# A change to a kernel

A Trainium2 kernel in Tile. Each change is traced through the code before it is run; then its result is given, and at the end why.

## The inputs

From the reference program:

~~~python
D_MODEL = 1024
BATCH = 1
SEQ = 1024
DEPTH = 2
GLA_HEADS = 4
GLA_DK = 64
GLA_DV = 128
GLA_GATE_RANK = 16
GLA_TAU = 16.0
GLA_CHUNK = 64
MLA_HEADS = 4
MLA_NOPE = 128
MLA_ROPE = 64
MLA_V = 128
MLA_Q_RANK = 256
MLA_KV_RANK = 128
ROPE_THETA = 10000.0
ATTN_BLOCK = 128
D_GLA = GLA_HEADS * GLA_DV
D_MLA = MLA_HEADS * MLA_V
D_MIX = D_GLA + D_MLA
D_FF = 4 * D_MODEL
N_MOD = 6
RMS_EPS = 1e-6
IN_SIZES = (GLA_HEADS * GLA_DK, GLA_HEADS * GLA_DK, D_GLA, D_GLA, GLA_GATE_RANK,
            MLA_Q_RANK, MLA_KV_RANK, MLA_ROPE)
D_IN = sum(IN_SIZES)
DEPTH_2 = 1
CHUNK = 64
EPS = 1e-6
D_MIX_2 = D_MODEL
HEAD_DIM = 64
A_WIDTH = 3 * D_MIX_2 // 8
A_HEADS = A_WIDTH // HEAD_DIM
A_BLOCK = 128
B_WIDTH = 3 * D_MIX_2 // 8
B_HEADS = B_WIDTH // HEAD_DIM
CONV_WIDTH = 4
LRU_C = 8.0
C_WIDTH = D_MIX_2 - A_WIDTH - B_WIDTH
C_GROUP_DIM = 16
C_GROUPS = C_WIDTH // C_GROUP_DIM
C_STATE = 64
OFF_A_U = 0
OFF_A_V = OFF_A_U + A_WIDTH
OFF_B_X = OFF_A_V + A_WIDTH
N_GROUPS = 4
TOP_K = 2
def setup_inputs(seed=0):
    out = dict(first_inputs(seed))
    for name, value in second_inputs(seed + 1).items():
        if name != "x":
            out[name + "_2"] = value
    return out
def setup_inputs(seed=0):
    import zlib
    import numpy as np
    out = dict(_drawn_inputs(seed))
    spreads = {}
    factors = {'gla_out_norm': 5.075,
     'q_a_norm': 8.0,
     'kv_a_norm': 7.131,
     'q_norm_nope': 8.0,
     'k_norm_nope': 8.0,
     'q_norm_rope': 8.0,
     'k_norm_rope': 8.0,
     'norm_mix_g_2': 4.18,
     'a_v_norm_g_2': 8.0,
     'a_spatial_b_2': 8.0,
     'b_conv_b_2': 4.822,
     'b_rg_b_2': 8.0,
     'b_ig_b_2': 8.0,
     'c_a_re_2': 8.0,
     'c_glu_b_2': 8.0,
     'mix_out_norm_g_2': 5.119,
     'norm_ffn_g_2': 4.619,
     'router_group_b_2': 7.712,
     'router_expert_b_2': 23.343,
     'final_norm_g_2': 8.302}
    for name, (base, spread) in spreads.items():
        noise = np.random.default_rng([zlib.crc32(name.encode()), seed]).standard_normal(out[name].shape)
        drawn = base * np.exp(spread * noise) if base else spread * noise
        out[name] = jnp.asarray(drawn.astype(out[name].dtype))
    for name, factor in factors.items():
        out[name] = (out[name] * factor).astype(out[name].dtype)
    return out
~~~

## The kernel

This version passes the check below. Parts that the changes do not touch are left out, as marked.

~~~python
import numpy as np
from contextlib import ExitStack
import concourse.bass as bass
import concourse.tile as tile
from concourse import mybir
F32 = mybir.dt.float32
F32R = mybir.dt.float32r
I32 = mybir.dt.int32
AF = mybir.ActivationFunctionType
OP = mybir.AluOpType
AX = mybir.AxisListType
PSUM = bass.MemoryType.PSUM
DRAM = bass.MemoryType.DRAM
D = 1024
S = 1024
HALF = 512
EPS = 1e-6
NT = 8
NA, NB_ = 2, 1
LAG1, LAG2 = 1, 3
GLA_LEVELS = (64, 32, 16, 8, 4, 2, 1)
def host_constants():
# ... lines 23 to 28 left out
        same = (p[:, None] // (2 * m)) == (p[None, :] // (2 * m))
# ... lines 30 to 41 left out
    c["k_freq"] = np.tile(inv, 4).astype(np.float32)[:, None]
    return c
class Base:
    def __init__(self, nc, tc, ctx, I):
        self.nc, self.tc, self.ctx, self.I = nc, tc, ctx, I
        e = ctx.enter_context
        self.cp = e(tc.tile_pool(name="cp", bufs=1))
        self.sb = e(tc.tile_pool(name="sb", bufs=1))
        self.pp = e(tc.tile_pool(name="pp", bufs=1, space=PSUM))
        self.dr = e(tc.tile_pool(name="dr", bufs=1, space=DRAM))
        self.cnt = {"X": 8, "Y": 8, "Z": 8, "M": 8, "e": 1, "t2": 4, "tg": 7, "a2": 4, "rl": 3, "bt": 4, "wr": 2, "wh": 2, "wl": 2}
        self.pcnt = {"ps": 4, "pS": 3, "pO": 1}
        self.R = ("X", "Y", "Z", "M")
        self.uid = 0
        self.tab, self.tab_ins = None, []
    def nm(self, s):
        self.uid += 1
        return f"{s}_{self.uid}"
    def pg(self, tag, shape=(128, 1024), dt=F32):
        return self.sb.tile(list(shape), dt, tag=tag, name=self.nm(tag), bufs=self.cnt[tag])
    def t2(self, tag="t2", shape=(128, 512), dt=F32):
        return self.pg(tag, shape, dt)
    def ps(self, tag="ps", shape=(128, 512), dt=F32):
        return self.pp.tile(list(shape), dt, tag=tag, name=self.nm(tag), bufs=self.pcnt[tag])
    def small(self, tag, shape, dt=F32, bufs=4):
        return self.sb.tile(list(shape), dt, tag=tag, name=self.nm(tag), bufs=bufs)
    def const(self, name, shape, dt=F32):
        return self.cp.tile(list(shape), dt, tag=name, name=name)
    def load_const(self, name, src, shape, dt=F32, eng=None):
        t = self.const(name, shape, dt)
        (eng or self.nc.scalar).dma_start(t, src)
        return t
    def mm(self, out, lhsT, rhs, start=True, stop=True):
        self.nc.tensor.matmul(out, lhsT, rhs, start=start, stop=stop)
    def mm3(self, out, terms):
        n = len(terms)
        for i, (wh, wl, xh, xl) in enumerate(terms):
            self.mm(out, wh, xh, start=(i == 0), stop=False)
            self.mm(out, wh, xl, start=False, stop=False)
            self.mm(out, wl, xh, start=False, stop=(i == n - 1))
    def table(self, name):
        with ExitStack() as st:
            for i in self.tab_ins:
                st.enter_context(self.tc.issue_after(i))
            self.tab = self.nc.scalar.preload_act_table_set(name).ins
        self.tab_ins = []
    def act(self, *a, **k):
        if self.tab is None:
            r = self.nc.scalar.activation(*a, **k)
            self.tab_ins = self.tab_ins[-7:] + [r.ins]
            return r
        with self.tc.issue_after(self.tab):
            r = self.nc.scalar.activation(*a, **k)
        self.tab_ins.append(r.ins)
        return r
    def split(self, src, hi, lo):
        self.nc.scalar.activation(hi, src, AF.Copy)
        self.nc.vector.tensor_sub(lo, src, hi)
    def wpage(self, pieces, a, b, eng=None):
        raw = self.pg("wr", (128, a, b))
        for sel, src in pieces:
            self.last_w = (eng or self.nc.sync).dma_start(sel(raw) if sel else raw, src)
        hi, lo = self.pg("wh", (128, a, b), F32R), self.pg("wl", (128, a, b), F32R)
        self.split(raw, hi, lo)
        return hi, lo
    def wcols(self, w, c0, n=128):
        k = w.shape[0] // 128
        return self.wpage([(None, w[:, c0:c0 + n].rearrange("(k p) c -> p k c", p=128))], k, n)
    def rinv(self, psum, n, out, u=None):
        nc = self.nc
        if u is not None:
            self.act(u, psum, AF.Ln, scale=1.0 / n, bias=self.eps)
            self.act(u, u, AF.Exp, scale=-0.5)
            nc.scalar.activation(out, u, AF.Square)
            nc.vector.scalar_tensor_tensor(out, psum, n * EPS, out, op0=OP.add, op1=OP.mult)
            nc.vector.tensor_scalar(out, out, -0.5 / n, 1.5, op0=OP.mult, op1=OP.add)
            nc.vector.tensor_mul(out, out, u)
            return
        self.act(out, psum, AF.Ln, scale=1.0 / n, bias=self.eps)
        self.act(out, out, AF.Exp, scale=-0.5)
    def setup_consts(self):
        nc = self.nc
        I = self.I
        self.ident = self.load_const("ident", I["k_ident"], (128, 128))
        self.ones = self.const("ones", (128, 128))
        nc.vector.memset(self.ones, 1.0)
        self.eps = self.const("eps", (128, 1))
        nc.vector.memset(self.eps, EPS)
        self.one = self.ones[:, 0:1]
    def sigmoid_(self, out, x):
        self.act(out, x, AF.Exp, scale=-1.0)
        self.act(out, out, AF.Ln, bias=self.one)
        self.act(out, out, AF.Exp, scale=-1.0)
class Block1(Base):
    def setup_block1(self):
# ... lines 137 to 139 left out
        for a in range(2):
            for r in range(2):
                rs = slice(64 * r, 64 * r + 64)
                nc.vector.memset(self.hmask[rs, a:a + 1], 1.0 if a == r else 0.0)
                nc.vector.memset(self.hbias[rs, a:a + 1], 0.0 if a == r else -1e4)
        self.xd = [self.dr.tile([128, 1024], F32, tag=f"xd{i}", name=f"xd{i}") for i in range(NT)]
        self.sgd = [self.dr.tile([128, 1024], F32, tag=f"sgd{i}", name=f"sgd{i}") for i in range(4)]
        self.god = [self.dr.tile([128, 1024], F32, tag=f"god{i}", name=f"god{i}") for i in range(4)]
        self.lc = [{"mod": self.const(f"mod{l}", (128, 48))} for l in range(2)]
    def load_block1(self):
        nc, I = self.nc, self.I
# ... lines 151 to 172 left out
    def cond(self):
        nc, I = self.nc, self.I
        c = self.const("c", (128, 8))
        nc.scalar.dma_start(c, I["c"][0].rearrange("(k p) -> p k", p=128))
        self.cnd = self.const("cnd", (128, 8))
        self.silu_ins = nc.scalar.activation(self.cnd, c, AF.Silu)
    def ada_bias(self, l):
        nc = self.nc
        br = self.t2("rl", (48, 128))
        nc.scalar.dma_start(br, self.I["b_ada"][l].rearrange("(k p) -> k p", p=128))
        p = self.ps("pO")
        nc.tensor.transpose(p[:, 0:48], br, self.ident[0:48, 0:48])
        nc.vector.tensor_copy(self.lc[l]["mod"], p[:, 0:48])
    def ada_steps(self, l, js, tags=("wr",)):
        nc, I = self.nc, self.I
        mod = self.lc[l]["mod"]
        for j in js:
            p = self.ps("pO")
            for q in range(2):
                c0 = j * 1024 + q * 512
                acc = self.t2("rl")
                for k4 in range(4):
                    raw = self.pg(tags[k4 % len(tags)], (128, 2, 512))
                    nc.sync.dma_start(raw, I["w_ada"][l, k4 * 256:k4 * 256 + 256, c0:c0 + 512].rearrange("(k p) c -> p k c", p=128))
                    for i in range(2):
                        kt = 2 * k4 + i
                        c = self.cnd[:, kt:kt + 1]
                        if kt == 0:
                            nc.vector.tensor_scalar_mul(acc, raw[:, i, :], c)
                        else:
                            nc.vector.scalar_tensor_tensor(acc, raw[:, i, :], c, acc, op0=OP.mult, op1=OP.add)
                    yield
                for i in range(4):
                    self.mm(p[:, 4 * q + i:4 * q + i + 1], acc[:, 128 * i:128 * i + 128], self.one)
            m = mod[:, 8 * j:8 * j + 8]
            nc.vector.scalar_tensor_tensor(m, p[:, 0:8], 1.0 if j in (1, 4) else 0.0, m, op0=OP.add, op1=OP.add)
    def modc(self, l, j, kt):
        return self.lc[l]["mod"][:, 8 * j + kt:8 * j + kt + 1]
    def load_x(self):
        nc, I = self.nc, self.I
        x = I["x"][0]
        self.x = [self.pg(self.R[0]) for _ in range(NT)]
        for hf in range(2):
            rows = []
            for i in range(4):
                r = self.pg(self.R[3])
                t = hf * 4 + i
                nc.scalar.dma_start(r, x[t * 128:t * 128 + 128, :])
                rows.append(r)
            for kt in range(NT):
                p = self.ps()
                for i in range(4):
                    nc.tensor.transpose(p[:, 128 * i:128 * i + 128], rows[i][:, kt * 128:kt * 128 + 128], self.ident)
                dst = self.x[kt][:, hf * HALF:hf * HALF + HALF]
                if kt % 2:
                    nc.vector.tensor_copy(dst, p)
                else:
                    nc.scalar.activation(dst, p, AF.Copy)
                self.x_done(kt, hf, False)
            self.norm_half(hf, *self.adaptive(0, 0))
        with self.tc.issue_after(self.last_lo.ins):
            for kt in range(NT):
                nc.gpsimd.dma_start(self.xd[kt], self.x[kt])
    def x_done(self, kt, hf, spill):
        nc = self.nc
        x = self.x[kt][:, hf * HALF:hf * HALF + HALF]
        if spill:
            nc.gpsimd.dma_start(self.xd[kt][:, hf * HALF:hf * HALF + HALF], x)
        if kt == 0:
            self.sq = [self.t2("bt")]
            nc.scalar.activation(self.sq[0], x, AF.Square)
            return
        sq = self.t2()
        nc.scalar.activation(sq, x, AF.Square)
        if kt < NT - 1:
            nc.vector.tensor_add(self.sq[0], self.sq[0], sq)
        else:
            self.sq.append(sq)
    def norm_half(self, hf, s1, sh):
        nc = self.nc
        hs = slice(hf * HALF, hf * HALF + HALF)
        p = self.ps("pO")
        for i, t in enumerate(self.sq):
            self.mm(p, self.ones, t, start=(i == 0), stop=(i == 1))
        r = self.t2()
        self.rinv(p, D, r)
        if hf == 0:
            self.h = [None, None]
        self.h[hf] = []
        for kt in range(NT):
            pg = self.pg(self.R[1 + hf], dt=F32R)
            hi, lo = pg[:, 0:HALF], pg[:, HALF:]
            a = self.t2()
            nc.vector.scalar_tensor_tensor(a, self.x[kt][:, hs], s1(kt), r, op0=OP.mult, op1=OP.mult)
            if sh is None:
                nc.scalar.activation(hi, a, AF.Copy)
                (nc.gpsimd if kt % 2 else nc.vector).tensor_sub(lo, a, hi)
            elif kt % 2:
                nc.scalar.activation(a, a, AF.Identity, bias=sh(kt))
                nc.scalar.activation(hi, a, AF.Copy)
                self.last_lo = nc.gpsimd.tensor_sub(lo, a, hi)
            else:
                nc.scalar.activation(hi, a, AF.Identity, bias=sh(kt))
                nc.vector.scalar_tensor_tensor(lo, a, sh(kt), hi, op0=OP.add, op1=OP.subtract)
            self.h[hf].append((hi, lo))
    def adaptive(self, l, j):
        return lambda kt: self.modc(l, j + 1, kt), lambda kt: self.modc(l, j, kt)
    def rope_tables(self):
        nc, I = self.nc, self.I
        Z = self.R[2]
        pi = self.pg(Z, dt=I32)
        nc.gpsimd.dma_start(pi, I["positions"].to_broadcast([128, 1024]))
        fr = self.load_const("freq", I["k_freq"], (128, 1), eng=nc.gpsimd)
        ang = self.pg(Z)
        nc.vector.tensor_copy(ang, pi)
        nc.vector.tensor_scalar_mul(ang, ang, fr)
        k = self.pg(Z)
        magic = 12582912.0
        nc.vector.tensor_scalar_mul(k, ang, float(np.float32(1.0 / (2 * np.pi))))
        nc.vector.tensor_scalar_add(k, k, magic)
        nc.vector.tensor_scalar_add(k, k, -magic)
        c1 = 6.28125
        c2 = float(np.float32(np.round((2 * np.pi - c1) * 2 ** 22) / 2 ** 22))
        c3 = float(np.float32(2 * np.pi - c1 - c2))
        self.two_pi = (c1, c2, c3)
        for c in self.two_pi:
            nc.vector.scalar_tensor_tensor(ang, k, -c, ang, op0=OP.mult, op1=OP.add)
        pic = float(np.float32(3.1415925))
        nc.vector.tensor_scalar(ang, ang, -pic, pic, op0=OP.max, op1=OP.min)
        sn = self.pg(Z)
        cs = self.pg(Z)
        hp = self.hp = self.const("hp", (128, 1))
        nc.vector.memset(hp, float(np.float32(np.pi / 2)))
        nc.scalar.activation(sn, ang, AF.Sin)
        nc.scalar.activation(k, ang, AF.Abs)
        last = nc.scalar.activation(cs, k, AF.Sin, scale=-1.0, bias=hp)
        self.snd = self.dr.tile([128, 1024], F32, tag="snd", name="snd")
        self.csd = self.dr.tile([128, 1024], F32, tag="csd", name="csd")
        nc.gpsimd.dma_start(self.snd, sn)
        nc.gpsimd.dma_start(self.csd, cs)
        with self.tc.issue_after(last.ins):
            with self.tc.issue_after(self.silu_ins.ins):
                nc.scalar.preload_act_table_set("natural_log_exp_and_others")
    def proj(self, page, hf, p, m=128):
        wh, wl = page
        self.mm3(p, [(wh[:, kt, :m], wl[:, kt, :m], *self.h[hf][kt]) for kt in range(NT)])
    def weave(self, *streams):
        streams = list(streams)
        while streams:
            for st in list(streams):
                for _ in range(st[1]):
                    if next(st[0], self) is self:
                        streams.remove(st)
                        break
    def mixer(self, l, side=None):
        nc, I = self.nc, self.I
        X, H0, H1, W = self.R
        lc = self.lc[l]
        w = I["w_in"][l]
        HS = [slice(0, HALF), slice(HALF, S)]
        def aside(n):
            if side is not None:
                for _ in range(n):
                    with self.tc.issue_after(self.last_w.ins):
                        next(side, None)
        wk = w.rearrange("(k p) c -> p k c", p=128)
        tga = [None, None]
        raw = [[None, None] for _ in range(3)]
        def low_units(hf):
            pa = self.wpage([(lambda r: r[:, :, 0:64], wk[:, :, 1936:2000]),
                             (lambda r: r[:, :, 64:80], wk[:, :, 1536:1552])], 8, 80)
            p = self.ps()
            self.proj(pa, hf, p[0:80, :], 80)
            tga[hf] = self.t2("tg")
            nc.scalar.activation(tga[hf][0:80, :], p[0:80, :], AF.Copy)
            yield
            for i, c0 in enumerate((1552, 1680, 1808)):
                page = self.wcols(w, c0)
                p = self.ps()
                self.proj(page, hf, p)
                raw[i][hf] = self.t2("tg")
                nc.vector.tensor_copy(raw[i][hf], p)
                aside(1)
                yield
        gq = [self.pg(X) for _ in range(2)]
        gk = [self.pg(X) for _ in range(2)]
        ready = set()
        def qk_units(T):
            for dst, c00, sc in ((gq, 0, 0.125), (gk, 256, 1.0)):
                page = self.wcols(w, c00 + 128 * T)
                for hf in range(2):
                    p = self.ps()
                    self.proj(page, hf, p)
                    nc.scalar.activation(dst[T][:, HS[hf]], p, AF.Copy, scale=sc)
                    aside(1)
                    yield
            ready.add(("qk", T))
# ... lines 370 to 389 left out
        def decays(hf):
            wg = self.t2("rl", (128, 256))
            nc.gpsimd.dma_start(wg[64:80], I["w_gate_up"][l])
            for T in range(2):
                p = self.ps("pS")
                self.mm(p, wg[64:80, 128 * T:128 * T + 128], tga[hf][64:80, :])
                z = self.t2()
                nc.scalar.activation(z, p, AF.Identity, bias=lc["bg"][:, T:T + 1])
                e = self.t2()
                nc.scalar.activation(e, z, AF.Abs)
                nc.scalar.activation(e, e, AF.Exp, scale=-1.0)
                nc.scalar.activation(e, e, AF.Ln, bias=self.one)
                nc.vector.scalar_tensor_tensor(e, z, 0.0, e, op0=OP.min, op1=OP.subtract)
                b = self.t2("bt")
                for c in range(4):
                    cc = slice(128 * c, 128 * c + 128)
                    nc.vector.tensor_tensor_scan(b[:, cc], self.ones, e[:, cc], 0.0, op0=OP.mult, op1=OP.add)
                bt[T][hf] = b
                yield
        wq = I["w_q_up"][l].rearrange("(k p) (h c) -> p k h c", p=128, c=192)
        def pe_units():
            ppe = self.wpage([(lambda r, k=k: r[:, k, :].rearrange("p (h c) -> p h c", c=64), wq[:, k, :, 128:192]) for k in range(2)], 2, 256)
            for hf in range(2):
# ... lines 413 to 415 left out
                for i in range(2):
                    cc = slice(128 * i, 128 * i + 128)
                    p = self.ps()
                    self.mm3(p, [(ppe[0][:, k, cc], ppe[1][:, k, cc], mqh[k][:, HS[hf]], mql[k][:, HS[hf]]) for k in range(2)])
# ... lines 420 to 422 left out
        def ropes():
            while "pe" not in ready:
                yield
            for hf in range(2):
                cs = self.t2("rl")
                sn = self.t2("rl")
                nc.gpsimd.dma_start(cs, self.csd[:, HS[hf]])
                nc.gpsimd.dma_start(sn, self.snd[:, HS[hf]])
                for page, gain in ((kpe, lc["kr"]), (qpe[0], lc["qr"]), (qpe[1], lc["qr"])):
                    t = page[:, HS[hf]]
# ... lines 433 to 438 left out
                    self.mm(p, self.rot, t)
                    nc.vector.tensor_mul(u, p, sn)
                    nc.gpsimd.tensor_mul(t, t, cs)
                    nc.gpsimd.tensor_add(t, t, u)
                    yield
        for _ in low_units(0):
# ... lines 445 to 449 left out
        def gv_units(hf):
            accs = [self.ps() for _ in range(4)]
            for k2 in range(4):
                wh, wl = self.wpage([(None, w[k2 * 256:k2 * 256 + 256, 512:1024].rearrange("(k p) c -> p k c", p=128))], 2, 512)
                for i in range(4):
                    ts = slice(i * 128, i * 128 + 128)
                    for j in range(2):
                        kt = 2 * k2 + j
# ... lines 458 to 467 left out
        def gva(t, head):
            return gv[t // 2][:, (t % 2) * 512 + 128 * head:(t % 2) * 512 + 128 * head + 128]
        state = [None, None]
        atts = {}
        def gla_in(hf, T):
# ... lines 473 to 478 left out
            for a in range(2):
                nc.vector.tensor_scalar_mul(qm[a], q, self.hmask[:, a:a + 1])
            att = atts[hf, T] = [self.t2("a2") for _ in range(2)]
            for a in range(2):
                p = self.ps("pS")
                for c in range(4):
                    cc = slice(128 * c, 128 * c + 128)
                    self.mm(p[:, cc], k[:, cc], qm[a][:, cc])
                nc.vector.tensor_mul(att[a].rearrange("p (c t) -> p c t", t=128), p.rearrange("p (c t) -> p c t", t=128),
                                     self.ident[:, None, :].to_broadcast([128, 4, 128]))
            yield
            for li, m in enumerate(GLA_LEVELS):
                P = self.t2("tg")
# ... lines 492 to 498 left out
                for a in range(2):
                    nc.scalar.activation(Rq[:, a, :].rearrange("p (n m) -> p n m", m=m), Pv[:, :, 1, :], AF.Exp, scale=1.0 / 16,
                                         bias=self.hbias[:, a:a + 1])
                nc.scalar.activation(Pv[:, :, 0, :], Pv[:, :, 0, :], AF.Exp, scale=1.0 / 16)
                eng = nc.gpsimd if li % 2 else nc.vector
                eng.tensor_mul(Rq.rearrange("p a (n m) -> p a n m", m=m), Rq.rearrange("p a (n m) -> p a n m", m=m),
# ... lines 505 to 509 left out
                for a in range(2):
                    dst = att[a].rearrange("p (c n u m) -> p c n u m", c=4, u=2, m=m)[:, :, :, 1, :]
                    src = p.rearrange("p (c a n m) -> p c a n m", c=4, a=2, m=m)[:, :, a, :, :]
                    msk = self.levels[:, li:li + 1, :].rearrange("p o (n m) -> p o n m", m=m).to_broadcast([128, 4, 64 // m, m])
                    nc.vector.copy_predicated(dst, msk, src)
                yield
        def gla_out(hf, T):
# ... lines 517 to 523 left out
            dec = self.small("dec", (128, 4), bufs=8)
            nc.scalar.activation(dec, b4[:, :, 127], AF.Exp, scale=1.0 / 16)
            kd = self.t2("tg")
            kd4 = kd.rearrange("p (c t) -> p c t", t=128)
            nc.vector.tensor_sub(kd4, b4[:, :, 127:128].to_broadcast([128, 4, 128]), b4)
            nc.scalar.activation(kd, kd, AF.Exp, scale=1.0 / 16)
            nc.gpsimd.tensor_mul(kd, kd, k)
            pkd = self.ps("pS")
# ... lines 532 to 536 left out
            for a in range(2):
                nc.scalar.activation(qd[a], b, AF.Exp, scale=1.0 / 16, bias=self.hbias[:, a:a + 1])
                nc.gpsimd.tensor_mul(qd[a], qd[a], q)
            yield
            for cp in range(2):
                po = self.ps("pS" if cp else "pO")
                for c in (2 * cp, 2 * cp + 1):
                    t = hf * 4 + c
                    cc = slice(128 * c, 128 * c + 128)
                    for a in range(2):
                        oc = slice(256 * a + 128 * (c % 2), 256 * a + 128 * (c % 2) + 128)
                        if t > 0:
                            self.mm(po[:, oc], state[T], qd[a][:, cc], start=True, stop=False)
# ... lines 550 to 567 left out
                for a in range(2):
                    t0 = hf * HALF + 256 * cp
                    nc.gpsimd.dma_start(self.god[2 * T + a][:, t0:t0 + 256], r[:, 256 * a:256 * a + 256])
                yield
        def go_units():
            for e in range(4):
                page = self.wcols(w, 1024 + 128 * e)
                for hf in range(2):
# ... lines 576 to 584 left out
                    yield
        scale = float(192 ** -0.5)
        mh, ml = [None] * 8, [None] * 8
        live = [True]
        def gla_steps():
            yield from chain(*(f(hf, T) for f, hf, T in (
                (gla_in, 0, 0), (gla_in, 0, 1), (gla_out, 0, 0), (gla_in, 1, 0), (gla_out, 0, 1), (gla_in, 1, 1),
                (gla_out, 1, 0), (gla_out, 1, 1))))
            live[0] = False
        def gla_gate(head, hf):
            if hf == 0:
                mh[head], ml[head] = self.pg(X, dt=F32R), self.pg(X, dt=F32R)
            o, sg = self.t2("rl"), self.t2("rl")
            nc.gpsimd.dma_start(o, self.god[head][:, HS[hf]])
            nc.gpsimd.dma_start(sg, self.sgd[head][:, HS[hf]])
            nc.gpsimd.tensor_mul(o, o, sg)
            self.split(o, mh[head][:, HS[hf]], ml[head][:, HS[hf]])
        def mla_steps():
# ... lines 603 to 607 left out
            for t in range(8):
                ts = slice(128 * t, 128 * t + 128)
                p = self.ps()
                self.mm3(p, [(mkh[:, ts], mkl[:, ts], kvh[:, :, 128:256], kvl[:, :, 128:256])])
# ... lines 612 to 614 left out
            def mva(t, head):
                return mv[t // 2][:, (t % 2) * 512 + 128 * head:(t % 2) * 512 + 128 * head + 128]
            ups = {}
            def mla_up(head):
# ... lines 619 to 621 left out
                for hf in range(2):
                    for dst, gain, terms in (
                        (qn, lc["qn"], [(pqn[0][:, k, 128 * head:128 * head + 128], pqn[1][:, k, 128 * head:128 * head + 128],
                                         mqh[k][:, HS[hf]], mql[k][:, HS[hf]]) for k in range(2)]),
# ... lines 626 to 633 left out
                        self.rinv(pss, 128, r, sq)
                        nc.vector.scalar_tensor_tensor(dst[:, HS[hf]], p, gain, r, op0=OP.mult, op1=OP.mult)
                        yield
            yield from mla_up(0)
            coming = None
            outs = {}
            def attn_a(head, qb):
                qn, kn = ups[head]
                hb = slice(64 * (head % 2), 64 * (head % 2) + 64)
                qp = qpe[head // 2]
                qs = slice(128 * qb, 128 * qb + 128)
                nk = (qb + 1) * 128
                st = self.small("st", (128, 8), bufs=6)
                nb = (nk + 511) // 512
                banks, prs = [], []
                for bi in range(nb):
                    n = min(512, nk - 512 * bi)
                    ks = slice(512 * bi, 512 * bi + n)
                    p = self.ps("ps" if live[0] else "pS")
                    self.mm(p[:, :n], qn[:, qs], kn[:, ks], start=True, stop=False)
# ... lines 654 to 658 left out
                if nb == 2:
                    nc.vector.tensor_tensor(st[:, 0:1], st[:, 0:1], st[:, 1:2], op=OP.max)
                nc.vector.tensor_scalar_mul(st[:, 2:3], st[:, 0:1], -scale)
                for bi, (p, n) in enumerate(banks):
                    pr = self.t2("t2" if live[0] else "tg")
                    nc.scalar.activation(pr[:, :n], p[:, :n], AF.Exp, scale=scale, bias=st[:, 2:3], accum_out=st[:, 3 + bi:4 + bi])
                    prs.append((pr, n))
                if nb == 2:
# ... lines 667 to 669 left out
            def attn_b(head, qb, state_):
# ... lines 671 to 673 left out
                out, on = outs[head]
                oc = slice(128 * (qb % 4), 128 * (qb % 4) + 128)
                for bi, (pr, n) in enumerate(prs):
                    pt = self.ps()
# ... lines 678 to 684 left out
                    for j in range(n // 128):
                        kb = 4 * bi + j
                        self.mm(out[:, oc], pts[:, 128 * j:128 * j + 128], mva(kb, head), start=(kb == 0), stop=(kb == qb))
                nc.scalar.activation(on[:, oc], out[:, oc], AF.Copy, scale=st[:, 5:6])
                if qb % 4 == 3:
                    hf = qb // 4
# ... lines 691 to 721 left out
        for hf in range(2):
# ... lines 723 to 731 left out
    def mlp(self, l, following, side=None):
        nc, I = self.nc, self.I
        A = self.R[3]
        HS = [slice(0, HALF), slice(HALF, S)]
        wu, wd = I["w_mlp_up"][l], I["w_mlp_down"][l]
        NC = 16
        acts = {}
        def aside(n):
            if side is not None:
                for _ in range(n):
                    with self.tc.issue_after(self.last_w.ins):
                        next(side, None)
        def up(c, hfs):
# ... lines 745 to 747 left out
            for j in range(2):
# ... lines 749 to 757 left out
                aside(1)
        def down(c, hfs, last=False):
            ah, al = acts[c][:2], acts[c][2:]
            for q in range(2):
                wh, wl = self.wpage([(None, wd[256 * c:256 * c + 256, 512 * q:512 * q + 512].rearrange("(k p) c -> p k c", p=128))], 2, 512)
                for hf in hfs:
                    for i in range(4):
                        ct = 4 * q + i
                        cc = slice(128 * i, 128 * i + 128)
                        p = self.ps()
                        self.mm3(p, [(wh[:, j, cc], wl[:, j, cc], ah[j][:, HS[hf]], al[j][:, HS[hf]]) for j in range(2)])
                        nc.vector.scalar_tensor_tensor(self.x[ct][:, HS[hf]], p, self.modc(l, 5, ct), self.x[ct][:, HS[hf]],
                                                       op0=OP.mult, op1=OP.add)
                        if last:
                            self.x_done(ct, hf, True)
                aside(1)
        for hf in range(2):
# ... lines 775 to 780 left out
        for hf in range(2):
# ... lines 782 to 784 left out
def host_constants2():
    c = {}
    p = np.arange(128)
    c["k_e16"] = np.tile(np.eye(16, dtype=np.float32), (2, 1))
    return c
class Block2(Block1):
    def setup_block2(self):
        nc, I = self.nc, self.I
# ... lines 793 to 809 left out
        for n in ("xr", "xi", "yr", "yi", "pc", "ps"):
            dd[n] = self.dr.tile([128, 8, 128], F32, tag="s5" + n, name="s5" + n)
        dd["k"] = self.dr.tile([16, 16, 240], F32, tag="s5k", name="s5k")
        dd["m"] = self.dr.tile([128, 16, 128], F32, tag="s5m", name="s5m")
    def norm2(self):
        return lambda kt: self.c2["nm"][:, kt:kt + 1], None
    def s5_prep(self):
        nc, I = self.nc, self.I
        V, G, ACT = nc.vector, nc.gpsimd, nc.scalar
        dq = nc.gpsimd
        W = self.t2("tg", (128, 64, 8))
        n_ = [0]
        def new(k=1):
            r = W[:, n_[0]:n_[0] + k, :]
            n_[0] += k
            return r[:, 0, :] if k == 1 else r
        are, aim, dt = new(), new(), new()
# ... lines 827 to 831 left out
        u, v, w = new(), new(), new()
        def exp_tanh(dst, src, scale, tmp, tmp2):
            self.act(tmp, src, AF.Tanh, scale=scale)
            V.tensor_scalar(tmp2, tmp, -1.0, 1.0, op0=OP.mult, op1=OP.add)
            V.reciprocal(tmp2, tmp2)
            V.scalar_tensor_tensor(dst, tmp, 1.0, tmp2, op0=OP.add, op1=OP.mult)
        exp_tanh(dt, dt, 1.0 / 16, u, v)
        for _ in range(3):
            V.tensor_mul(dt, dt, dt)
        al, be = new(), new()
# ... lines 842 to 858 left out
        V.memset(pi[:, 0, :], 0.0)
        self.act(pi[:, 1, :], be, AF.Sin)
        ACT.activation(u, be, AF.Abs)
        self.act(pr[:, 1, :], u, AF.Sin, scale=-1.0, bias=self.hp)
        def cmul_steps(dr, di, ar, ai, br, bi, tmp, eng):
            eng.tensor_mul(dr, ar, br)
            eng.tensor_mul(tmp, ai, bi)
            yield
            eng.tensor_sub(dr, dr, tmp)
            eng.tensor_mul(di, ar, bi)
            yield
            eng.tensor_mul(tmp, ai, br)
            eng.tensor_add(di, di, tmp)
            yield
        def cmul(*a):
            for _ in cmul_steps(*a):
                pass
        X = new(8)
# ... lines 877 to 919 left out
        for i in range(2):
            for th in range(2):
                nc.tensor.transpose(p[:, 256 * i + 128 * th:256 * i + 128 * th + 128], cv[:, i, th], self.ident)
            for a in range(2):
                rs = slice(64 * a, 64 * a + 64)
                V.tensor_copy(ct[rs, i], p[rs, 256 * i:256 * i + 256].rearrange("p (t a c) -> p a t c", a=2, c=16)[:, a])
        yield
# ... lines 927 to 935 left out
        for th in range(2):
# ... lines 937 to 940 left out
            yield from cmul_steps(xr, xi, ar, ai, br, bi, t1, G)
            for src, nme in ((xr, "xr"), (xi, "xi")):
                p = self.ps("pO")
                for T in range(4):
                    nc.tensor.transpose(p[:, 128 * T:128 * T + 128], src[:, T].rearrange("p s c -> p (s c)"), self.ident)
                o = self.t2("bt", (128, 4, 128))
                ACT.activation(o.rearrange("p t c -> p (t c)"), p, AF.Copy)
# ... lines 948 to 973 left out
        for th in range(2):
# ... lines 975 to 979 left out
            for a in range(2):
                dst = self.s5d["k"].rearrange("(t a) c j -> a c t j", a=2)[a, :, 4 * th:4 * th + 4, :]
                dq.dma_start(dst[:, :, 0:112], zz[16 * a:16 * a + 16])
                dq.dma_start(dst[:, :, 112:240], kt[16 * a:16 * a + 16])
        yield
        kd = self.s5d["k"].rearrange("g c j -> c g j")
# ... lines 986 to 1013 left out
    def s5_x(self, w):
# ... lines 1015 to 1017 left out
        for gi in range(2):
            page = self.wcols(w, 1536 + 128 * gi)
            for hf in range(2):
                p = self.ps()
                self.proj(page, hf, p)
                nc.scalar.activation(raw[gi][:, HALF * hf:HALF * hf + HALF], p, AF.Copy)
        for gi in range(2):
            for q in range(2):
                p = self.ps("pS")
                for j in range(4):
                    src = raw[gi].rearrange("p (k s) -> p s k", s=8)[:, 4 * q + j, :]
                    nc.tensor.transpose(p[:, 128 * j:128 * j + 128], src, self.ident)
                for j in range(4):
# ... lines 1031 to 1037 left out
    def s5(self, xt, th):
        nc, I = self.nc, self.I
        V, G, ACT = nc.vector, nc.gpsimd, nc.scalar
        dq = nc.gpsimd
        T0 = 4 * th
        def load(nme, tag):
            t = self.t2(tag, (128, 4, 128))
            dq.dma_start(t, self.s5d[nme][:, T0:T0 + 4, :])
            return t
# ... lines 1047 to 1064 left out
        vr, vi, t1, t2 = (self.t2("tg") for _ in range(4))
# ... lines 1066 to 1071 left out
        wr, wi = self.t2("tg"), self.t2("tg")
        for T in range(4):
            cc = slice(128 * T, 128 * T + 128)
            R = self.c2["R"][:, T0 + T:T0 + T + 1].to_broadcast([128, 128])
# ... lines 1076 to 1082 left out
        t1, t2 = self.t2("tg"), self.t2("tg")
# ... lines 1084 to 1090 left out
        M = self.pg(self.R[0], (128, 8, 128))
# ... lines 1092 to 1103 left out
    def s5_gelu(self, ytm):
        nc = self.nc
        V, ACT = nc.vector, nc.scalar
# ... lines 1107 to 1122 left out
        nc, I = self.nc, self.I
# ... lines 1124 to 1126 left out
        for hf in range(2):
# ... lines 1128 to 1137 left out
    def lru_prep(self):
        nc = self.nc
        V, ACT = nc.vector, nc.scalar
        lam = self.c2["lam"]
        W = self.const("c2lw", (128, 4, 3))
# ... lines 1143 to 1145 left out
        self.act(s, s, AF.Sigmoid, scale=-1.0)
# ... lines 1147 to 1160 left out
        nc, I = self.nc, self.I
# ... lines 1162 to 1186 left out
    def lru_gates(self, bx, gt):
        nc = self.nc
        V, G, ACT = nc.vector, nc.gpsimd, nc.scalar
# ... lines 1190 to 1215 left out
    def lru_scan(self, bx, rt):
        nc = self.nc
        V, G, ACT = nc.vector, nc.gpsimd, nc.scalar
# ... lines 1219 to 1234 left out
    def sgu_sum(self, vt, hf):
        ss = self.ps("pO")
        for j in range(3):
            sq = self.t2()
            self.nc.scalar.activation(sq, vt[j][:, HALF * hf:HALF * hf + HALF], AF.Square)
            self.mm(ss, self.ones, sq, start=(j == 0), stop=(j == 2))
        return ss
    def sgu(self, vt, hf):
        nc = self.nc
        V, G, ACT = nc.vector, nc.gpsimd, nc.scalar
        hs = slice(HALF * hf, HALF * hf + HALF)
# ... lines 1246 to 1271 left out
        hs = slice(HALF * hf, HALF * hf + HALF)
# ... lines 1273 to 1284 left out
    def mixer2(self):
        nc, I = self.nc, self.I
        V, G, ACT = nc.vector, nc.gpsimd, nc.scalar
        A, B, C, W = self.R
        w = I["w_in_2"][0]
        HS = [slice(0, HALF), slice(HALF, S)]
        GELU, LNEXP = "gelu_apprx_tanh_and_others", "natural_log_exp_and_others"
        def proj3(dst, c0, act, fn, hfs=(0, 1)):
            for j in range(3):
                page = self.wcols(w, c0 + 128 * j)
                for hf in hfs:
                    p = self.ps()
                    self.proj(page, hf, p)
                    act(dst[j][:, HS[hf]], p, fn)
# ... lines 1299 to 1319 left out
        for hf in range(2):
# ... lines 1321 to 1324 left out
        for hf in range(2):
# ... lines 1326 to 1338 left out
        for hf in range(2):
# ... lines 1340 to 1347 left out
CAP = (3, 3, 2, 2, 2, 2) + (1,) * 10
NB = sum(CAP)
NOV = 10
NBLK = NB + NOV
BASE = tuple(int(v) for v in np.cumsum((0,) + CAP[:-1]))
ORDER = (0, 6, 2, 7, 8, 3, 9, 10, 4, 11, 12, 5, 13, 14, 15, 1)
def host_constants3():
    c = {}
    p = np.arange(128)
    c["k_before"] = (p[:, None] < p[None, :]).astype(np.float32)
    e = np.arange(16)
    row = np.concatenate([(e[None, :] < e[:, None]).astype(np.float32).ravel(),
                          np.array(CAP, np.float32) * 128, np.array(BASE, np.float32) * 128,
                          np.arange(128, dtype=np.float32), (np.arange(8)[:, None] * 128 + 0 * np.arange(1)[None]).ravel().astype(np.float32),
                          np.array([4, 3, 2, 1], np.float32)])
    c["k_route"] = row.astype(np.float32)[None, :]
    return c
NROUTE = 256 + 16 + 16 + 128 + 8 + 4
class Block3(Block2):
    def setup_block3(self):
        nc, I = self.nc, self.I
        g = nc.gpsimd
        self.hnd = self.dr.tile([1024, 1024], F32, tag="hnd", name="hnd")
        self.ysd = self.dr.tile([NBLK * 128, 1024], F32, tag="ysd", name="ysd")
        self.ovd = self.dr.tile([128, NOV], I32, tag="ovd", name="ovd")
        z = self.pg("e")
        nc.gpsimd.memset(z, 0.0)
        for j in range(NB, NBLK):
            g.dma_start(self.ysd[128 * j:128 * j + 128, :], z)
    def moe_load(self):
        nc, I = self.nc, self.I
# ... lines 1379 to 1382 left out
        self.before = pack[:, 0:128]
# ... lines 1384 to 1393 left out
        wr = self.wrt = pack[:, 160:320].rearrange("p (k e) -> p k e", e=20)
# ... lines 1395 to 1399 left out
    def rt_part(self, a, n):
        return self.rt[:, a:a + n]
    def moe_begin(self):
        g = self.nc.gpsimd
        self.xt = [self.pg(self.R[3]) for _ in range(NT)]
        self.ss = self.small("r_ss", (128, 8, 2), bufs=1)
        self.rstd = self.small("r_r", (128, 8), bufs=1)
        self.gain = self.t2("tg"), self.t2("tg")
        for q in range(2):
            g.dma_start(self.gain[q], self.I["norm_ffn_g_2"][:, 512 * q:512 * q + 512].to_broadcast([128, 512]))
        self.lt = self.ps("pO", (128, 8, 20))
    def moe_half(self, hf):
        nc, I = self.nc, self.I
        V, ACT = nc.vector, nc.scalar
        hs = slice(HALF * hf, HALF * hf + HALF)
# ... lines 1415 to 1441 left out
    def moe_route(self):
        nc, I = self.nc, self.I
        V, G, ACT = nc.vector, nc.gpsimd, nc.scalar
        A, B, C, W = self.R
# ... lines 1446 to 1461 left out
        L = sm("L", (128, 8, 20))
        V.tensor_mul(L, self.lt, self.rstd[:, :, None].to_broadcast([128, 8, 20]))
        V.tensor_add(L, L, self.rb[:, None, :].to_broadcast([128, 8, 20]))
        w4 = self.rt_part(424, 4)
        def first(dst, v, m, tmp, tm):
            V.reduce_max(m, v, axis=AX.X)
            V.tensor_tensor(tmp, v, m[:, :, None].to_broadcast([128, 8, 4]), op=OP.is_equal)
            V.tensor_mul(tmp, tmp, w4[:, None, :].to_broadcast([128, 8, 4]))
            V.reduce_max(tm, tmp, axis=AX.X)
            V.tensor_tensor(dst, tmp, tm[:, :, None].to_broadcast([128, 8, 4]), op=OP.is_equal)
# ... lines 1472 to 1499 left out
        E = [sm("E0", n16), sm("E1", n16)]
# ... lines 1501 to 1503 left out
        H = sm("H", n16)
# ... lines 1505 to 1535 left out
        for dst, c0 in ((cap, 256), (base, 272)):
# ... lines 1537 to 1570 left out
        self.slot = []
# ... lines 1572 to 1595 left out
    def rinv_small(self, s, out, u):
        nc = self.nc
        V, ACT = nc.vector, nc.scalar
        V.tensor_scalar(s, s, 1.0 / D, EPS, op0=OP.mult, op1=OP.add)
        self.act(u, s, AF.Ln)
        self.act(u, u, AF.Exp, scale=-0.5)
        V.tensor_mul(out, u, u)
        V.tensor_mul(out, out, s)
        V.tensor_scalar(out, out, -0.5, 1.5, op0=OP.mult, op1=OP.add)
        V.tensor_mul(out, out, u)
    def gather_x(self, idx):
# ... lines 1607 to 1618 left out
        return hi, lo
    def weight(self, src):
        nc = self.nc
        raw = self.pg(self.R[1], (128, 2, 512))
        nc.sync.dma_start(raw, src.rearrange("o (k p) c -> p (o k) c", p=128))
        hi, lo = self.pg(self.R[0], (128, 2, 512), F32R), self.pg(self.R[0], (128, 2, 512), F32R)
        self.split(raw, hi, lo)
        return hi, lo
    def gate_up(self, ev, xs):
        nc, I = self.nc, self.I
# ... lines 1629 to 1641 left out
        hs = []
# ... lines 1643 to 1648 left out
    def turn(self, hs):
        nc = self.nc
        ht = []
        for h in hs:
            p = self.ps("pO")
            for j in range(4):
                nc.tensor.transpose(p[:, 128 * j:128 * j + 128], h[:, 128 * j:128 * j + 128], self.ident)
            hi, lo = self.t2("tg", dt=F32R), self.t2("tg", dt=F32R)
            self.split(p, hi, lo)
            ht.append((hi, lo))
        return ht
    def down(self, ev, ht, store):
        nc, I = self.nc, self.I
# ... lines 1662 to 1678 left out
        nc, I = self.nc, self.I
        def gather(r):
            return [self.gather_x(self.tok[:, BASE[r] + b:BASE[r] + b + 1]) for b in range(CAP[r])]
        def store(r):
            def f(b, q, o):
                r0 = 128 * (BASE[r] + b)
                (nc.sync if r == ORDER[-1] else nc.gpsimd).dma_start(self.ysd[r0:r0 + 128, 512 * q:512 * q + 512], o)
            return f
# ... lines 1687 to 1700 left out
    def moe_overflow(self):
        nc = self.nc
        n = nc.values_load(self.nov[0:1, 0:1], min_val=0, max_val=NOV)
        with self.tc.For_i(0, n, 1) as i:
            ev = nc.sync.value_load(self.ovi[0:1, bass.ds(i, 1)], min_val=0, max_val=15)
            idx = self.small("oidx", (128, 1), I32, 1)
            nc.sync.dma_start(idx, self.ovd[:, bass.ds(i, 1)])
            hs = self.gate_up(ev, [self.gather_x(idx)])
            self.down(ev, self.turn(hs), lambda b, q, o: nc.sync.dma_start(
                self.ysd[bass.ds(i * 128 + NB * 128, 128), 512 * q:512 * q + 512], o))
    def moe_combine(self, out):
        nc, I = self.nc, self.I
        V, G, ACT = nc.vector, nc.gpsimd, nc.scalar
# ... lines 1714 to 1738 left out
    def run(self, out):
        self.block1()
        self.mixer2()
        self.moe_route()
        self.moe_experts()
        self.moe_overflow()
        self.moe_combine(out)
# ... lines 1746 to 1751 left out
        for _ in self.ada_steps(0, (0, 1), (self.R[1], self.R[1], self.R[1], self.R[2])):
# ... lines 1753 to 1762 left out
    def side1(self):
        self.table("silu_and_others")
        yield from self.s5_prep()
        self.table("sigmoid_and_others")
        self.lru_prep()
        self.table("natural_log_exp_and_others")
        yield
        yield from self.mixer2_load()
        yield from self.moe_load()
def kernel(**inputs):
# ... lines 1773 to 1778 left out
    I = {n: nc.dram_tensor(n, a.shape, mybir.dt.from_np(a.dtype), kind="ExternalInput").ap() for n, a in arrays.items()}
    out = nc.dram_tensor("out_0_dram", (1, S, D), F32, kind="ExternalOutput").ap()
# ... lines 1781 to 1786 left out
~~~

## The check

Each version is built for the chip and then run in the instruction-level simulator with its race detector on. The run must end, and the outputs must be finite and agree with the reference within bounds. A version can fail by a data race, a semaphore race, a deadlock, NaN or inf, wrong values, a read of memory that it has not written, or a refusal by the build. The simulator fills memory that was never written with NaN and refuses most reads of bytes that still belong to an earlier tile. Tile gives a tile its slot at its first write; tiles of one tag take their slots in the order in which the code first writes them, while other ready work may be reordered; a deadlock over slots is found when the kernel is built.

## Change 1, to the kernel above

~~~diff
--- before.py
+++ after.py
@@ -217,7 +217,7 @@
             for i in range(4):
                 r = self.pg(self.R[3])
                 t = hf * 4 + i
-                nc.scalar.dma_start(r, x[t * 128:t * 128 + 128, :])
+                (nc.sync if hf else nc.scalar).dma_start(r, x[t * 128:t * 128 + 128, :])
                 rows.append(r)
             for kt in range(NT):
                 p = self.ps()
@@ -233,6 +233,8 @@
         with self.tc.issue_after(self.last_lo.ins):
             for kt in range(NT):
                 nc.gpsimd.dma_start(self.xd[kt], self.x[kt])
+            for dst, src in zip((self.snd, self.csd), self.rope_sc):
+                nc.gpsimd.dma_start(dst, src)
     def x_done(self, kt, hf, spill):
         nc = self.nc
         x = self.x[kt][:, hf * HALF:hf * HALF + HALF]
@@ -308,8 +310,7 @@
         last = nc.scalar.activation(cs, k, AF.Sin, scale=-1.0, bias=hp)
         self.snd = self.dr.tile([128, 1024], F32, tag="snd", name="snd")
         self.csd = self.dr.tile([128, 1024], F32, tag="csd", name="csd")
-        nc.gpsimd.dma_start(self.snd, sn)
-        nc.gpsimd.dma_start(self.csd, cs)
+        self.rope_sc = sn, cs
         with self.tc.issue_after(last.ins):
             with self.tc.issue_after(self.silu_ins.ins):
                 nc.scalar.preload_act_table_set("natural_log_exp_and_others")
~~~

### Trace

1. The hunks, in order.
- `load_x` row loads: for `hf` = 1 the four DMAs into tag M tiles move from `nc.scalar` to `nc.sync`. Each is (128, 1024) F32.
- `load_x` tail: inside `issue_after(self.last_lo.ins)`, after the eight `xd` stores, two gpsimd DMAs copy `self.rope_sc` to `self.snd` and `self.csd`.
- `rope_tables`: the two gpsimd stores of `sn` and `cs` go away, and `self.rope_sc = sn, cs` keeps the tiles. Both tiles carry tag Z, which has 8 slots.

2. Row loads. M has 8 slots and the loads take 4 + 4 rows, so the second half waits for none of the first half's rows. Rows 512 to 1023 of `x` go to tiles 4 to 7, as before. SP is a legal HWDGE issuer for a plain HBM to SBUF copy. The transposes read the rows, and Tile makes them wait for each DMA's completion. The queue change opens no race.

3. Definition order. `load_x` reads `self.rope_sc`, `self.snd` and `self.csd`, which only `rope_tables` assigns. The calls in `block1` are left out. The new read needs `rope_tables` to be traced earlier, and the diff is consistent only with that order. The reverse order would stop the build on a missing attribute.

4. Operands and readers. The stores copy SBUF F32 (128, 1024) to DRAM F32 (128, 1024), legal on gpsimd. The readers are `dma_start(cs, self.csd[:, HS[hf]])` and its twin in `ropes`, traced in `mixer`. If the stores run, they are traced before those reads, and Tile's tracking orders write before read. No unwritten DRAM read follows from the move itself.

5. How long do `sn` and `cs` now hold their Z slots? In `rope_tables` Z is taken by `pi`, `ang`, `k`, `sn`, `cs`: 5 of 8. `pi` ends with the copy to `ang`; `ang` and `k` end with the ScalarE calls. Before the change `sn` and `cs` ended with two DMAs that waited only for the Sin results. Now their last readers are the two DMAs at the tail of `load_x`. A release depends on all accessors, so both slots stay taken until those DMAs have read them.

6. What must precede those DMAs? `issue_after(self.last_lo.ins)` adds an edge for instructions on the engine of `last_lo`. `adaptive(0, 0)` gives a non-None `sh`, so `kt % 2` true runs `self.last_lo = nc.gpsimd.tensor_sub(lo, a, hi)`. After `norm_half(1, ...)` the attribute names the instruction for `hf` = 1, `kt` = 7. It is on gpsimd, as the DMAs are, so the edge applies.

7. Which slots does that instruction need? `norm_half` calls `self.pg(self.R[1 + hf], dt=F32R)`. For `hf` = 0 this is Y, 8 pages in 8 slots. For `hf` = 1 it is `R[2]`, tag Z, also 8 pages. Trips by hand, with `sn` and `cs` held:
- `kt` = 0: 1 page + 2 = 3 slots.
- `kt` = 3: 4 + 2 = 6.
- `kt` = 5: 6 + 2 = 8, full.
- `kt` = 6: its first write is the Identity activation into `hi`; it needs a ninth slot.
- `kt` = 7: needs a tenth, and `last_lo` comes after that.
The `raw` pages that `ada_steps` takes from `self.R[2]` are transient and do not help.

8. Could an `h[1]` page be freed early instead? `proj` on half 1 accumulates over `kt` 0 to 7 and so needs page 7. Many projections read page 0: `low_units`, `qk_units` and others. They pass through 4 `ps` slots, so a later one cannot obtain its bank until an earlier one has finished with `kt` = 7. Page 0 is released only after all its readers, hence after page 7 exists. No slot comes from there.

9. Could reordering issue the `sn` store ahead? The edge from step 6 forbids it. The circle is: page 6 waits for the release of `sn` or `cs`; that waits for the stores; the stores wait for `last_lo`; `last_lo` writes page 7, which is first written after page 6 in its tag. It closes on every schedule. An unseen rebinding of `self.R` between the two calls would be the only way out, and no printed line shows one.

10. Weighing. The queue move closes, and the DRAM ordering closes through tracking. The lifetime of `sn` and `cs` asks 10 live pages of 8 Z slots, independent of timing. The forecast is a slot deadlock found while the kernel is built, before any value is computed.

Verdict before the run: it deadlocks (chance of passing: 3 in 100).

### Result

The version deadlocked.

~~~text
DeadlockException: Deadlock detected!
Tile Z_110_475 (needed by I-478, InstActivation from kernel.py::277) is waiting for a slot of tag 'Z' of pool 'sb' (bufs=8); all of that tag's slots are held by Z_100_447, Z_102_453, Z_104_458, Z_106_464, Z_108_469, Z_4_119, Z_5_120, Z_98_442.
Tile wh_170_787 (needed by I-789, InstActivation from kernel.py::98) is waiting for a slot of tag 'wh' of pool 'sb' (bufs=2); all of that tag's slots are held by wh_154_693, wh_162_741.
Tile wr_186_876 (needed by I-877, InstDMACopy from kernel.py::196) is waiting for a slot of tag 'wr' of pool 'sb' (bufs=2); all of that tag's slots are held by wr_169_785, wr_181_843.
If the tiles on a line above must be live at the same time, raise bufs= for their tag or give some of them another tag.
  line 1782, in kernel: with tile.TileContext(nc, schedule_with_timeline_sim=True) as tc:
~~~

## Trying a fix

Step 9 found it: `Z_4_119` and `Z_5_120` are likely `sn` and `cs`, beside six `h[1]` pages, `Z_98_442` to `Z_108_469`; `Z_110_475` is page 6. A repair must order both stores after the first half's `last_lo`, which needs only Y pages.

~~~diff
--- before.py
+++ after.py
@@ -231,9 +231,11 @@
                 self.x_done(kt, hf, False)
             self.norm_half(hf, *self.adaptive(0, 0))
+            if hf == 0:
+                with self.tc.issue_after(self.last_lo.ins):
+                    for dst, src in zip((self.snd, self.csd), self.rope_sc):
+                        nc.gpsimd.dma_start(dst, src)
         with self.tc.issue_after(self.last_lo.ins):
             for kt in range(NT):
                 nc.gpsimd.dma_start(self.xd[kt], self.x[kt])
-            for dst, src in zip((self.snd, self.csd), self.rope_sc):
-                nc.gpsimd.dma_start(dst, src)
     def x_done(self, kt, hf, spill):
         nc = self.nc
~~~

The stores now follow `last_lo` of `hf` = 0, `kt` = 7, whose pages are in Y. They can finish without any `h[1]` page, so `sn` and `cs` return two Z slots and pages 6 and 7 fit. The second-half loads stay on `nc.sync`, and the stores stay deferred and traced before `ropes` reads them. The remaining risk is a left-out user of Y or Z that holds a slot; the six pages in the message make that unlikely. Chance of passing: 92 in 100.

The patched version passed the check.

The run confirms that storing `sn` and `cs` after the first half's `last_lo` breaks the slot cycle; the patched version was not run on a chip. This cures the fault, but gives up part of the change: the two stores leave the tail of `load_x`. "needs only Y pages" is too narrow: that chain also takes `t2` tiles and PSUM banks. Nor must a repair use that instruction: any order in which neither store waits for page 6 or 7 of the second half would break this cycle. The queue move was not tested alone.

## Why change 1 failed

The rule is that a slot returns only after its tile's last access. It comes from Tile's release, which depends on all accessors. Before the change, the stores in `rope_tables` waited only for the Sin results, so `sn` and `cs` could leave tag Z without any page of the second half. The `wh` and `wr` lines of the message are likely work backed up behind the Z wait.

On a chip. The build stops while the instructions are being ordered, so no program exists and nothing reaches a chip.

The trace in hindsight. The forecast was right. Steps 5, 6, 7 and 9 decided it and hold: the longer life of `sn` and `cs`, the edge to `last_lo`, the count of Z slots, and the circle that these close.

Step 3 rested on the left-out calls in `block1`. The numbering of the tile names in the message supports its order, with `rope_tables` traced first. Step 7's "transient" `raw` pages and step 9's doubt about a rebinding of `self.R` also rested in part on unseen lines. The holders all carry tag Z and their numbers fit two tiles of `rope_tables` and six pages of `norm_half`, so both readings are likely. The patched version, which changes only when the two stores are ordered, passed, as those readings predict.

To carry over. When a change delays the last access of a tile behind another instruction, count the slots of that tile's tag which must be held at the same time for that instruction to run, leaving out tiles that can be released earlier. Add the tiles now kept alive, and compare the sum with `bufs`.
